# A change to a kernel

A Trainium2 kernel in raw Bass. Each change is traced through the code before it is run; then its result is given, and at the end why.

## The inputs

From the reference program:

~~~python
D_MODEL = 1024
BATCH = 1
SEQ = 512
DEPTH = 1
GDN_HEADS = 8
GDN_DK = 128
GDN_DV = 128
SSD_HEADS = 16
SSD_HEADDIM = 64
SSD_GROUPS = 2
SSD_STATE = 128
CONV_K = 4
CHUNK = 64
D_FF = 2816
FFN_CONV_K = 3
EPS = 1e-6
GDN_QK = GDN_HEADS * GDN_DK
GDN_V = GDN_HEADS * GDN_DV
SSD_D = SSD_HEADS * SSD_HEADDIM
SSD_BC = SSD_GROUPS * SSD_STATE
SSD_HPG = SSD_HEADS // SSD_GROUPS
MIX_WIDTH = GDN_V + SSD_D
GDN_CONV_CH = 2 * GDN_QK + GDN_V
SSD_CONV_CH = SSD_D + 2 * SSD_BC
IN_SPLITS = (GDN_QK, GDN_QK, GDN_V, GDN_V, GDN_HEADS, GDN_HEADS,
             SSD_D, SSD_D, SSD_BC, SSD_BC, SSD_HEADS)
D_IN_PROJ = sum(IN_SPLITS)
DEPTH_2 = 2
Q_BLOCK = 128
NORM_EPS = 1e-6
SB_HEADS = 8
SB_HEAD_DIM = 64
SB_WIDTH = SB_HEADS * SB_HEAD_DIM
POOL_WINDOWS = (2, 4, 8, 16)
POOL_GROUPS = len(POOL_WINDOWS)
POOL_WIDTH = D_MODEL - SB_WIDTH
POOL_GROUP_DIM = POOL_WIDTH // POOL_GROUPS
EVEN_IN_WIDTH = 3 * SB_WIDTH + POOL_WIDTH
EVEN_MIX_WIDTH = SB_WIDTH + POOL_WIDTH
GLA_HEADS = 4
def setup_inputs(seed=0):
    out = dict(first_inputs(seed))
    for name, value in second_inputs(seed + 1).items():
        if name != "x":
            out[name + "_2"] = value
    return out
def setup_inputs(seed=0):
    import zlib
    import numpy as np
    out = dict(_drawn_inputs(seed))
    spreads = {}
    factors = {'ffn_conv_b': 2.775,
     'mix_norm_even_2': 5.283,
     'sb_q_gain_2': 8.0,
     'sb_k_gain_2': 8.0,
     'mix_norm_odd_2': 4.386,
     'gla_b_a_2': 26.933,
     'gla_o_gain_2': 23.639,
     'ffn_norm_2': 4.37,
     'ffn_conv_b_2': 8.0}
    for name, (base, spread) in spreads.items():
        noise = np.random.default_rng([zlib.crc32(name.encode()), seed]).standard_normal(out[name].shape)
        drawn = base * np.exp(spread * noise) if base else spread * noise
        out[name] = __import__('jax').numpy.asarray(drawn.astype(out[name].dtype))
    for name, factor in factors.items():
        out[name] = (out[name] * factor).astype(out[name].dtype)
    return out
~~~

## The kernel

This version passes the check below. Parts that the changes do not touch are left out, as marked.

~~~python
from contextlib import ExitStack
import numpy as np
import concourse.bass as bass
from concourse import mybir
F32 = mybir.dt.float32
F32R = mybir.dt.float32r
ALU = mybir.AluOpType
ACT = mybir.ActivationFunctionType
P = 128
S = 512
D = 1024
KD = D // P
# ... lines 13 to 20 left out
def at(base, i, per):
    return base if i is None else base + per * i
# ... lines 23 to 28 left out
def columns():
    c = Columns()
    for name, n in (("eps", 1), ("g_pre_mix", 8), ("g_post_mix", 8), ("g_pre_ffn", 8), ("g_post_ffn", 8),
# ... lines 32 to 34 left out
                    ("rows", 48), ("pool_count", 64)):
        c.add(name, n)
    return c
def program(nc, x_in, w8, w11, par_in, cst_in, small_in, out, plan):
    cols = columns()
    ctx = ExitStack()
    with ctx:
# ... lines 42 to 125 left out
        def split_hi(act, u, i, per, kt, first=None, behind=SPLIT):
            hi = whi[u % SPLIT] if first is None else first[0]
            act.wait_ge(raw_in[u % RAW], at(16 * (u // RAW + 1), i, 16 * per // RAW))
            if u >= SPLIT and first is None:
                act.wait_ge(unit_done, at(u - behind + 1, i, per))
            nc.scalar.activation(hi[:, 0:kt * P], raw[u % RAW][:, 0:kt * P], ACT.Copy).then_inc(w_hi_ready, 1)
        def split_lo(dve, u, i, per, kt, first=None, behind=SPLIT):
            hi, lo = (whi[u % SPLIT], wlo[u % SPLIT]) if first is None else first
# ... lines 134 to 151 left out
        def fan(pe, c, hi, lo, ready, after=None):
            u0, n = c["u"], c["fan"]
            w = [c["first"][j] if j < 2 else (whi[(u0 + j) % SPLIT], wlo[(u0 + j) % SPLIT]) for j in range(n)]
# ... lines 155 to 166 left out
        def multiply(pe, u, t, i, per, per_t, kt, hi, lo, start=True, stop=True, ready=None, part=None, c=None):
# ... lines 168 to 220 left out
        def later_act(act, c, gain, made):
# ... lines 222 to 225 left out
            next_splits(split_hi, act, c["next"])
# ... lines 227 to 247 left out
        def tail_act(act, c, gain, made):
            ahead_act(act, c, gain, made, KD - 1)
            last_splits(split_hi, act, c["next"]["u"] + 1, 3, KD, c["next"]["first"])
            next_splits(split_hi, act, c["next"])
# ... lines 252 to 285 left out
        def post_dve(dve, c, y, gain, later, later_gain):
# ... lines 287 to 298 left out
            next_splits(split_lo, dve, later["next"])
# ... lines 300 to 306 left out
        def up_act(act, c):
            u0, t0, p0 = c["u"], c["t"], c["pair"]
            def body(g, i):
                def n(base, per):
                    return at(base + per * g, i, per)
# ... lines 312 to 333 left out
        def up_dve(dve, c):
            u0, t0 = c["u"], c["t"]
            def body(g, i):
                def n(base, per):
                    return at(base + per * g, i, per)
# ... lines 339 to 354 left out
        def up_pool(pool, c):
            t0, p0 = c["t"], c["pair"]
            def body(g, i):
                def n(base, per):
                    return at(base + per * g, i, per)
# ... lines 360 to 386 left out
        def back_pe(pe, c, kt, units, hi, lo, ready, square=False, first=None):
            u0, t0 = c["u"], c["t"]
            per = 4 // units
            def body(g, i):
                for j in range(4):
# ... lines 392 to 397 left out
                    if first and g == 0 and j == 0:
                        first()
# ... lines 400 to 468 left out
        def gla_act(act, c):
            u0, t0 = c["u"], c["t"]
            def read(j, out, func=ACT.Copy, scale=1.0, rows=P):
# ... lines 472 to 475 left out
                nc.scalar.activation(out, accum(c, j)[0:rows, :], func, scale=scale).then_inc(acc_read, 1)
# ... lines 477 to 490 left out
            read(0, gla_low[0:16, :], rows=16)
# ... lines 492 to 703 left out
        def span(kb):
            return slice(kb * P, S)
# ... lines 706 to 883 left out
        def sb_pe(pe, c):
# ... lines 885 to 899 left out
            def scores(h):
                i, r = h // 2, slice(HD * (h % 2), HD * (h % 2) + HD)
# ... lines 902 to 931 left out
            def values(i):
# ... lines 933 to 935 left out
                for kb in range(4):
                    for j in range(2):
                        h, r = 2 * i + j, slice(HD * j, HD * j + HD)
# ... lines 939 to 977 left out
        NC, NH = S // P, 8
# ... lines 979 to 1003 left out
        def head_of(table, cols_, base, h):
            v = table[:, base:base + NC * cols_].rearrange("p (c n) -> p c n", c=NC)
# ... lines 1006 to 1013 left out
        def tables_act(act):
            nc.scalar.activation(t_neg[:, :], col("rows", 24, 24), ACT.Exp).then_inc(a_steps, 1)
# ... lines 1016 to 1032 left out
        def tables_dve(dve):
# ... lines 1034 to 1036 left out
            nc.vector.tensor_tensor(arg[:, :, 8:32], ps[:, :, 8:32],
                                    col("rows", 0, 24).unsqueeze(1).to_broadcast([P, NC, 24]), ALU.add).then_inc(a_dve, 1)
# ... lines 1039 to 1064 left out
            return place(name, n * S, FREE + k * TILE)
        c_tap, c_step, c_silu = sem("l_tap_ready"), sem("l_conv_step"), sem("l_silu_ready")
        def tap_act(act, c, cv):
            nc.scalar.activation(cv.out, acc[(c["t"] + cv.unit) % 2][:, :], ACT.Identity, scale=par[:, cv.col + 3:cv.col + 4],
                                 bias=par[:, cv.col + 4:cv.col + 5]).then_inc(c_tap, 1)
        def tap_dve(dve, c, cv, b):
            a, o = acc[(c["t"] + cv.unit) % 2], cv.out
            if b == 1:
                dve.wait_ge(c_tap, cv.m + 1)
            else:
                dve.wait_ge(c_step, 2 * cv.m + b - 1)
            nc.vector.scalar_tensor_tensor(out=o[:, b:S], in0=a[:, 0:S - b], scalar=par[:, cv.col + 3 - b:cv.col + 4 - b],
                                           in1=o[:, b:S], op0=ALU.mult, op1=ALU.add
                                           ).then_inc(acc_read if b == 3 else c_step, 1)
        class Conv:
            def __init__(self, out, unit, col0, m):
                self.out, self.unit, self.col, self.m = out, unit, col0, m
        AM, QK, QD, KN = (at_tile("l_" + n, 8 + 8 * k, 8) for k, n in enumerate(("am", "qk", "qd", "kn")))
        conv_q, conv_k = [at_tile(f"l_q{j}", 40 + j) for j in range(2)], [at_tile(f"l_k{j}", 42 + j) for j in range(2)]
        l_sq, l_rs = [at_tile(f"l_sq{j}", 44 + j) for j in range(2)], [at_tile(f"l_rs{j}", 46 + j) for j in range(2)]
        l_qn, l_gb, l_e, l_eu, l_eg = (at_tile("l_" + n, 3 + k) for k, n in enumerate(("qn", "gb", "e", "eu", "eg")))
        l_blk, l_tmp, l_inv = at_tile("l_blk", 0, 2), at_tile("l_tmp", 2), small
        conv_v, l_z = at_tile("l_v", 40), [at_tile(f"l_z{j}", 42 + 2 * j) for j in range(2)]
        l_xt = [at_tile(f"l_xt{j}", k) for j, k in enumerate((45, 41, 43))]
        l_x, l_m, l_yt, l_small, l_t, l_vb, l_kd = (at_tile("l_" + n, k) for n, k in (
            ("x", 46), ("m", 47), ("yt", 5), ("small", 6), ("t", 7), ("vb", 3), ("kd", 4)))
        l_ors = place("l_ors", S, tab0 + (664 * 4 + LINE - 1) // LINE * LINE)
        l_r, l_state = l_small[:, 0:P], l_small[:, 3 * P:4 * P]
        l_vn = [l_small[:, P:2 * P], l_small[:, 2 * P:3 * P]]
        PLANE = P * P + P
        a_dram = nc.dram_tensor("a_dram", [NH, NC * PLANE], F32, kind="Internal")
        x_dram, xt_dram = (nc.dram_tensor(n, [NH, NC * PLANE], F32, kind="Internal") for n in ("x_dram", "xt_dram"))
        def dram_head(t, h):
# ... lines 1098 to 1104 stand in the diff
            return Conv(conv_k[h % 2][:, :], 2 + 2 * h, cols.start["conv"] + 15 * h + 5, 2 * h + 1)
        def v_conv(h):
            return Conv(conv_v[:, :], 17 + 2 * h, cols.start["conv"] + 15 * h + 10, 2 * NH + h)
        def s_conv(j):
            return Conv(tile(conv_out, j), 33 + j, cols.start["ssd_conv"] + 5 * j, 3 * NH + j)
        s_step, s_sq, s_rs, s_e, s_egb = (sem("l_" + n) for n in (
            "prep_act_step", "qk_squared", "qk_rs", "decay_ready", "egb_ready"))
        p_sum, p_prod = sem("l_qk_summed"), sem("l_products_done")
        GCB, KK, SCORES = 1, 2, 3
        c_n, c_a, c_qk = (sem("l_" + n) for n in ("qk_normed", "a_ready", "scores_ready"))
        g_gb, g_eu, g_qd = (sem("l_" + n) for n in ("gb_ready", "decay_masked", "qd_ready"))
        a_stored, blk_in, z_filled, x_spread, x_in_ = (sem("l_" + n) for n in (
            "a_stored", "blocks_in", "zeros_stored", "inverses_stored", "x_in"))
        xt_in = [sem(f"l_xt_in{j}") for j in range(3)]
        g_zero, c_inv = sem("l_zero_ready"), sem("l_inverse_step")
        s_v, s_yt, s_vn, s_sqo, s_oln, s_ors = (sem("l_" + n) for n in (
            "v_silu", "yt_copied", "vn_copied", "o_squared", "o_ln", "o_rs"))
        p_vt, p_kt, p_yt, p_xyt, p_xy, p_p1, p_vn, p_s, p_o, p_osum = (sem("l_" + n) for n in (
            "v_turned", "k_turned", "yt_done", "xyt_done", "xy_done", "p1_done", "vn_done", "s_done", "o_done", "o_summed"))
        c_vb, c_kd, c_xt, c_x, c_r, c_st, c_t = (sem("l_" + n) for n in (
            "vb_ready", "kd_ready", "xt_updated", "x_updated", "r_ready", "state_ready", "t_ready"))
        g_m, g_o = sem("l_mask_ready"), sem("l_o_ready")
        def prep_act(act, c):
            u0, t0 = c["u"], c["t"]
            def rms(p, i):
                k = 1 - i
                act.wait_ge(p_sum, 2 * p + k + 1)
                if p:
                    act.wait_ge(c_n, 2 * p - 1 + i)
                nc.scalar.activation(l_rs[k][:, :], bank[k][:, :], ACT.Ln, bias=col("eps")).then_inc(s_step, 1)
                act.wait_ge(s_step, 8 * p + i + 3)
                nc.scalar.activation(l_rs[k][:, :], l_rs[k][:, :], ACT.Exp, scale=-0.5).then_inc(s_rs, 1)
            act.wait_ge(unit_done, u0 + 2)
# ... lines 1138 to 1158 left out
                act.wait_ge(unit_done, u0 + 2 * h + 2)
                if h >= 2:
                    act.wait_ge(c_n, 2 * h - 2)
                tap_act(act, c, q_conv(h) if h < NH else v_conv(0))
                split_hi(act, u0 + 3 + 2 * h, None, 0, KD)
                log_exp(act)
                rms(p, 0)
                rms(p, 1)
                act.wait_ge(p_prod, 3 * p + GCB)
                if p:
                    act.wait_ge(c_a, p)
                    act.wait_ge(g_eu, p)
                else:
                    act.wait_ge(a_steps, 8)
                for k in range(NC):
                    nc.scalar.activation(chunk(l_e, k), chunk(bank[2], k), ACT.Abs,
                                         bias=head_col(t_negsum, 8 * k, p)).then_inc(s_step, 1)
                act.wait_ge(s_step, 8 * p + 8)
                nc.scalar.activation(l_e[:, :], l_e[:, :], ACT.Exp, scale=-1.0).then_inc(s_e, 1)
                if p:
                    act.wait_ge(g_qd, p)
                nc.scalar.activation(l_eg[:, :], bank[2][:, :], ACT.Exp).then_inc(s_egb, 1)
        def decayed_dve(dve, p):
            dve.wait_ge(p_prod, 3 * p + KK)
            dve.wait_ge(s_e, p + 1)
            if p == 0:
                dve.wait_ge(a_steps, 8)
            for k in range(NC):
                last = nc.vector.scalar_tensor_tensor(out=chunk(tile(AM, p), k), in0=chunk(bank[3], k),
                                                      scalar=head_col(t_beta, 8 * k, p), in1=chunk(l_e, k),
                                                      op0=ALU.mult, op1=ALU.mult)
            last.then_inc(c_a, 1)
            dve.wait_ge(p_prod, 3 * p + SCORES)
# ... lines 1192 to 1203 stand in the diff
                if j:
                    dve.wait_ge(c_inv, base + 2 * j)
                nc.vector.tensor_tensor(t, a[:, j + 1:32, j:j + 1].to_broadcast([n, m, j + 1]),
                                        x[:, j:j + 1, 0:j + 1].to_broadcast([n, m, j + 1]), ALU.mult).then_inc(c_inv, 1)
                dve.wait_ge(c_inv, base + 2 * j + 1)
                nc.vector.tensor_tensor(x[:, j + 1:32, 0:j + 1], x[:, j + 1:32, 0:j + 1], t, ALU.subtract).then_inc(c_inv, 1)
# ... lines 1210 to 1216 stand in the diff
            tables_dve(dve)
            for b in (1, 2, 3):
                tap_dve(dve, c, q_conv(0), b)
            split_lo(dve, u0 + 3, None, 0, KD)
            softplus_dve(dve)
            for h in range(1, NH + 1):
                p = h - 1
                for b in (1, 2, 3):
                    tap_dve(dve, c, k_conv(p), b)
                split_lo(dve, u0 + 2 + 2 * h, None, 0, KD)
                if p == 0:
                    beta_exp_dve(dve)
# ... lines 1229 to 1235 stand in the diff
                dve.wait_ge(s_rs, 2 * p + 1)
                nc.vector.tensor_tensor(tile(KN, p), conv_k[p % 2][:, :], l_rs[1][:, :], ALU.mult).then_inc(c_n, 1)
                dve.wait_ge(s_rs, 2 * p + 2)
                if p:
                    dve.wait_ge(p_prod, 3 * (p - 1) + SCORES)
                    dve.wait_ge(g_qd, p)
# ... lines 1242 to 1248 stand in the diff
            nc.gpsimd.tensor_tensor(by_chunk(l_gb), head_of(t_ld, 24, 0, h), each_chunk(ones), ALU.mult).then_inc(g_gb, 1)
        def prep_pool(pool, c):
            nc.gpsimd.memset(l_inv[:, :], 0.0).then_inc(g_zero, 1)
            pool.wait_ge(a_dve, 4)
            decays_pool(pool, 0)
            for p in range(NH):
                pool.wait_ge(s_e, p + 1)
                if p:
                    pool.wait_ge(c_qk, p)
                nc.gpsimd.tensor_tensor(by_chunk(l_eu), by_chunk(l_e), each_chunk(upper), ALU.mult).then_inc(g_eu, 1)
                if p < NH - 1:
                    decays_pool(pool, p + 1)
                pool.wait_ge(s_egb, p + 1)
                pool.wait_ge(c_n, 2 * p + 2)
                nc.gpsimd.tensor_tensor(tile(QD, p), l_qn[:, :], l_eg[:, :], ALU.mult).then_inc(g_qd, 1)
                if p == 2:
                    pool.wait_ge(g_zero, 1)
                    pool.wait_ge(z_filled, 32 * NH)
                    nc.gpsimd.memset(l_inv[:, 0:1024:33], 1.0).then_inc(g_zero, 1)
        def four(out, lhs, rhs):
            for k in range(NC):
                last = nc.tensor.matmul(chunk(out, k), chunk(lhs, k), rhs if rhs is upper else chunk(rhs, k), start=True, stop=True)
            return last
        def products(pe, p):
            pe.wait_ge(c_n, 2 * p + 1)
            if p:
                pe.wait_ge(c_qk, p)
            four(bank[3], tile(KN, p), tile(KN, p)).then_inc(p_prod, 1)
            pe.wait_ge(c_n, 2 * p + 2)
            four(bank[4], tile(KN, p), l_qn).then_inc(p_prod, 1)
        def prep_pe(pe, c):
            def unit(n, part=None):
                multiply(pe, c["u"] + n, c["t"] + n, None, 0, 0, KD, HH, HL, part=part)
# ... lines 1282 to 1333 left out
        def heads_act(act, c):
# ... lines 1335 to 1345 left out
            for h in range(NH):
# ... lines 1347 to 1350 left out
                else:
                    act.wait_ge(x_spread, 32 * NH)
# ... lines 1353 to 1356 left out
                    o_rms_act(act, h - 1)
                if h < NH - 1:
                    yt_act(act, h + 1, 5)
                vn(h, 1)
                if h < NH - 1:
                    v_act(act, c, h + 1)
                vn(h, 2)
                if h < NH - 1:
                    z_act(act, c, h + 1)
                else:
                    act.wait_ge(unit_done, u0 + 35)
                    tap_act(act, c, s_conv(1))
                split_hi(act, u0 + 22 + 2 * h, None, 0, KD)
                if h < NH - 1:
                    yt_act(act, h + 1, 6)
                vn(h, 3)
                if h < NH - 1:
                    log_exp(act)
                act.wait_ge(p_o, h + 1)
                if h:
                    act.wait_ge(g_o, h)
                else:
                    act.wait_ge(g_qd, NH)
                nc.scalar.activation(l_t[:, :], bank[1 + h % 2][:, :], ACT.Square).then_inc(s_sqo, 1)
            act.wait_ge(unit_done, u0 + 36)
            tap_act(act, c, s_conv(2))
            split_hi(act, u0 + 37, None, 0, KD)
            log_exp(act)
            o_rms_act(act, NH - 1)
            for j in range(2):
                s_act(act, c, j)
            act.wait_ge(unit_done, u0 + 37)
            tap_act(act, c, s_conv(3))
# ... lines 1390 to 1396 stand in the diff
                dve.wait_ge(p_kt, h + 1)
                nc.vector.tensor_tensor(by_chunk(l_kd), by_chunk(bank[4]), head_of(t_exp, 24, 192, h), ALU.mult).then_inc(c_kd, 1)
            def vb(h):
                dve.wait_ge(p_vt, h + 1)
                if h == 0:
                    dve.wait_ge(g_qd, NH)
                else:
                    dve.wait_ge(c_r, 3 * h)
                nc.vector.tensor_tensor(by_chunk(l_vb), by_chunk(bank[3]), head_of(t_beta, 8, 0, h), ALU.mult).then_inc(c_vb, 1)
            def update(x, y, l, odd):
                x = half_blocks(x[:, :], l, odd)
                return nc.vector.tensor_tensor(x, x, y[:, 0:S // 2].rearrange("p (m b) -> p m b", b=1 << l), ALU.subtract)
            def xt(h, l):
                dve.wait_ge(p_xyt, 2 * h + l - 4)
                if l == 6:
                    dve.wait_ge(c_xt, 2 * h + 1)
                update(l_xt[h % 3], bank[5], l, 1).then_inc(c_xt, 1)
            def x(h):
                dve.wait_ge(p_xy, h + 1)
                update(l_x, bank[3], 5, 0).then_inc(c_x, 1)
            def state(h, k):
                dve.wait_ge(p_s, 3 * h + k + 1)
                if k == 0:
                    nc.vector.tensor_copy(l_state, bank[0][:, 2 * P:3 * P]).then_inc(c_st, 1)
                else:
                    dve.wait_ge(c_st, 3 * h + k)
                    nc.vector.scalar_tensor_tensor(out=l_state, in0=l_state, scalar=head_col(t_exp, 96 + 24 * k, h),
                                                   in1=bank[0][:, 2 * P:3 * P], op0=ALU.mult, op1=ALU.add).then_inc(c_st, 1)
            def rest(h, k):
                dve.wait_ge(p_p1, 3 * h + k)
                nc.vector.scalar_tensor_tensor(out=l_r, in0=bank[0][:, 0:P], scalar=head_col(t_nbe, 8 * k, h),
                                               in1=chunk(l_vb, k), op0=ALU.mult, op1=ALU.add).then_inc(c_r, 1)
            def normed(h):
                dve.wait_ge(s_ors, h + 1)
                nc.vector.scalar_tensor_tensor(out=l_t[:, :], in0=bank[1 + h % 2][:, :], scalar=col("gdn_norm"), in1=l_ors[:, :],
                                               op0=ALU.mult, op1=ALU.mult).then_inc(c_t, 1)
            decayed_dve(dve, NH - 1)
            dve.wait_ge(a_dve, 5)
# ... lines 1435 to 1444 stand in the diff
                state(h, 0)
                tap_dve(dve, c, cv, 1)
                if h:
                    normed(h - 1)
                rest(h, 1)
                tap_dve(dve, c, cv, 2)
                split_lo(dve, u0 + 21 + 2 * h, None, 0, KD)
                state(h, 1)
                tap_dve(dve, c, cv, 3)
                if more:
                    xt(h + 1, 5)
                rest(h, 2)
# ... lines 1457 to 1463 stand in the diff
                    vb(h + 1)
                else:
# ... lines 1466 to 1478 stand in the diff
            normed(NH - 1)
            for b in (1, 2, 3):
                tap_dve(dve, c, s_conv(3), b)
            split_lo(dve, u0 + 38, None, 0, KD)
        def heads_pool(pool, c):
            def mask(h, l):
                n = 2 * h + l - 5
                if n:
                    pool.wait_ge(p_yt, n)
                else:
                    pool.wait_ge(c_n, 2 * NH)
                pool.wait_ge(c_a, h + 1)
                nc.gpsimd.tensor_tensor(by_chunk(l_m), by_chunk(tile(AM, h)), each_chunk(level[l]), ALU.mult).then_inc(g_m, 1)
            def out(h):
                pool.wait_ge(c_t, h + 1)
# ... lines 1494 to 1503 stand in the diff
                if h < NH - 1:
                    mask(h + 1, 6)
                if h:
                    out(h - 1)
                if h < NH - 2:
                    mask(h + 2, 5)
            out(NH - 1)
        def heads_pe(pe, c):
            def unit(n, part):
                multiply(pe, c["u"] + n, c["t"] + n, None, 0, 0, KD, HH, HL, part=part)
            def blocks(out, lhs, rhs, l, odd):
                for k in range(NC):
                    last = nc.tensor.matmul(out[:, 64 * k:64 * k + 64].rearrange("p (m b) -> p m b", b=1 << l),
                                            chunk(lhs, k), half_blocks(chunk(rhs, k), l, odd), start=True, stop=True)
                return last
            def turn_k(h):
                if h:
                    pe.wait_ge(s_yt, 2 * h + 2)
                else:
                    pe.wait_ge(c_qk, NH)
                turn(pe, bank[4], tile(KN, h)).then_inc(p_kt, 1)
            def turn_v(h):
                pe.wait_ge(s_v, h + 1)
                if h:
                    pe.wait_ge(c_x, h + 1)
                else:
                    pe.wait_ge(c_a, NH)
                turn(pe, bank[3], conv_v).then_inc(p_vt, 1)
            def level_yt(h, l):
                pe.wait_ge(g_m, 2 * h + l - 4)
                if l == 5:
                    pe.wait_ge(xt_in[h % 3], 16 * (h // 3 + 1))
# ... lines 1536 to 1593 left out
                unit(a, 0)
                outputs(h, 0)
                if more:
                    level_yt(h + 1, 5)
                old_values(h, 1)
                unit(a, 1)
                new_values(h, 1)
                unit(a, 2)
                outputs(h, 1)
                if more:
                    level_xy(h + 1, 5)
                old_values(h, 2)
                unit(a, 3)
                new_values(h, 2)
                unit(b, 0)
                outputs(h, 2)
                if more:
                    level_yt(h + 1, 6)
                    turn_v(h + 1)
                old_values(h, 3)
                unit(b, 1)
                new_values(h, 3)
                unit(b, 2)
                outputs(h, 3)
                if more:
                    level_xy(h + 1, 6)
                    turn_k(h + 1)
                unit(b, 3)
                pe.wait_ge(s_sqo, h + 1)
                if more:
                    pe.wait_ge(c_vb, h + 2)
                nc.tensor.matmul(bank[3][:, :], ones, l_t[:, :], start=True, stop=True).then_inc(p_osum, 1)
            multiply(pe, c["u"] + 36, c["t"] + 36, None, 0, 0, KD, HH, HL)
# ... lines 1627 to 1646 stand in the diff
                elif h:
                    sp.wait_ge(c_n, 2 * NH)
                else:
                    sp.wait_ge(p_sum, 2 * NH)
                sp.dma_start(l_xt[h % 3][:, :].rearrange("p (c n) -> p c n", c=NC), dram_head(xt_dram, h)).then_inc(xt_in[h % 3], 16)
            def load_x(h):
                if h:
                    sp.wait_ge(p_xyt, 2 * h)
                else:
                    sp.wait_ge(c_n, 2 * NH)
                sp.dma_start(l_x[:, :].rearrange("p (c n) -> p c n", c=NC), dram_head(x_dram, h)).then_inc(x_in_, 16)
            for n, k in enumerate(place_of):
                u = c["u"] + n
                if u >= RAW:
                    sp.wait_ge(w_lo_ready, u - RAW + 1)
                sp.dma_start(raw[u % RAW][:, 0:KD * P], w8[c["w8"] + k:c["w8"] + k + 1, :, :].rearrange(
                    "a p c -> p (a c)")).then_inc(raw_in[u % RAW], 16)
                if n == 6:
                    sp.wait_ge(g_zero, 1)
# ... lines 1666 to 1672 stand in the diff
                    load_xt(0)
# ... lines 1674 to 1691 stand in the diff
                [tile(x_second, k) for k in range(4)]]
        sd_z, sd_btok, sd_xdt, sd_cbm, sd_xdd, sd_ytok, sd_t, sd_st = (at_tile("sd_" + n, k, m) for n, k, m in (
            ("z", 12, 4), ("btok", 16, 1), ("xdt", 17, 4), ("cbm", 25, 1), ("xdd", 26, 1), ("ytok", 27, 1), ("t", 28, 1),
            ("st", 29, 1)))
        sd_u, sd_e, sd_sq = ([at_tile(f"sd_{n}{j}", k + j) for j in range(2)] for n, k in (("u", 21), ("e", 23), ("sq", 30)))
        sd_sq += [at_tile(f"sd_sq{j}", 15 + j) for j in (2, 3)]
        d_u, d_xdd, d_scaled = sem("ssd_u_ready"), sem("ssd_xdd_ready"), sem("ssd_state_scaled")
        d_bt, d_cb, d_d, d_xt, d_yo, d_yd, d_s, d_yt, d_sum = (sem("ssd_" + n) for n in (
            "b_turned", "cb_done", "decay_done", "x_turned", "yoff_done", "ydiag_done", "state_done", "y_turned", "sum_done"))
        d_e, d_sq, d_ln, d_rs, d_zs = (sem("ssd_" + n) for n in ("exp_ready", "sq_ready", "ln_ready", "rs_ready", "z_silu"))
        d_btok, d_cbm, d_xdt, d_g, d_t, d_ytok, d_st, d_yf, d_yg, d_o = (sem("ssd_" + n) for n in (
            "btok_ready", "cbm_ready", "xdt_ready", "g_ready", "t_ready", "ytok_ready", "state_ready", "yf_ready",
            "gated", "o_ready"))
        def of_heads(table, col0, heads_, width):
            return table[:, col0:col0 + heads_].unsqueeze(2).to_broadcast([P, heads_, width])
        def by_head(t, heads_=8):
            return t[:, :].rearrange("p (h n) -> p h n", h=heads_)
        REST = [(sd_x[0][2], 4), (sd_x[0][3], 5)] + [(tile(sd_z, k), None) for k in range(4)] + [
            (sd_b[1], 6), (sd_c[1], 7)] + [(sd_x[1][k], 8 + k) for k in range(4)] + [
            (tile(sd_z, k), None) for k in range(4)]
        def unit_counts(c, k):
            return c["u"] + 37 + k, c["t"] + 37 + k, 24 + (REST[k][1] or 0)
        def rest_act(act, c, k):
            u, t, m = unit_counts(c, k)
            act.wait_ge(unit_done, u + 1)
            split_hi(act, u + 2, None, 0, KD)
            if REST[k][1]:
                w = cols.start["ssd_conv"] + 5 * REST[k][1]
                nc.scalar.activation(REST[k][0][:, :], acc[t % 2][:, :], ACT.Identity, scale=par[:, w + 3:w + 4],
                                     bias=par[:, w + 4:w + 5]).then_inc(c_tap, 1)
        def rest_dve(dve, c, k):
            u, t, m = unit_counts(c, k)
            o, a = REST[k][0], acc[t % 2]
# ... lines 1725 to 1741 left out
        def rest_pe(pe, c, k, part=None):
            u, t, _ = unit_counts(c, k)
            multiply(pe, u, t, None, 0, 0, KD, HH, HL, part=part)
        def ssd_act(act, c):
# ... lines 1746 to 1751 left out
            def chunks(g, first):
                log_exp(act)
                decays(4 * g)
                for k in range(NC):
                    if k < NC - 1:
                        decays(4 * g + k + 1)
                    rest_act(act, c, first + k)
# ... lines 1759 to 1762 left out
                for k in range(NC):
                    rest_silu(act, c, first + k, d_zs)
# ... lines 1765 to 1803 left out
        def ssd_dve(dve, c):
# ... lines 1805 to 1819 left out
            def chunks(g, first):
                masked(g, 0)
                steps(g, 0)
                for k in range(NC):
# ... lines 1824 to 1848 left out
                    rest_dve(dve, c, first + k)
# ... lines 1850 to 1918 left out
                            nc.gpsimd.tensor_tensor(by_head(sd_st), by_head(sd_st),
                                                    of_heads(t_exp, 96 + 24 * k + 8 + 8 * g, 8, 64), ALU.mult).then_inc(d_scaled, 1)
                    elif g == 0:
                        u_of(1, 0)
        def ssd_sums(pe, g):
            for k in range(4):
                pe.wait_ge(d_sq, 4 * g + k + 1)
                nc.tensor.matmul(bank[3][:, :], ones, sd_sq[k][:, :], start=k == 0, stop=k == 3).then_inc(d_sum, 1)
        def ssd_pe(pe, c):
            def decays(g, k):
                n = 4 * g + k
                for q in range(2):
                    pe.wait_ge(d_u, 2 * n + q + 1)
                    if n:
                        pe.wait_ge(d_e, 2 * (n - 1) + q + 1)
                    for j in range(4):
                        last = nc.tensor.matmul(chunk(bank[q], j), chunk(sd_u[q], j), upper, start=True, stop=True)
                    last.then_inc(d_d, 1)
            def start(g):
                pe.wait_ge(c_silu, 2 + 6 * g)
                if g:
                    pe.wait_ge(d_ytok, 4 * g)
                    pe.wait_ge(d_yf, 4 * g)
                turn(pe, bank[4], sd_b[g]).then_inc(d_bt, 1)
                for k in range(NC):
                    last = nc.tensor.matmul(chunk(bank[5], k), chunk(sd_b[g], k), chunk(sd_c[g], k), start=True, stop=True)
                last.then_inc(d_cb, 1)
                decays(g, 0)
            def chunks(g, first):
                for k in range(NC):
                    n = 4 * g + k
                    if k:
                        pe.wait_ge(d_st, 3 * g + k)
# ... lines 1952 to 1957 stand in the diff
                    for j in range(4):
                        last = nc.tensor.transpose(chunk(bank[2], j), chunk(sd_x[g][j], k), ident)
                    last.then_inc(d_xt, 1)
# ... lines 1961 to 1967 stand in the diff
                        nc.tensor.matmul(bank[3][:, :], chunk(sd_c[g], k), sd_st[:, :], start=True, stop=True).then_inc(d_yo, 1)
                    pe.wait_ge(d_xdt, n + 1)
                    pe.wait_ge(d_g, 2 * n + 2)
                    pe.wait_ge(d_btok, g + 1)
                    if n:
                        pe.wait_ge(d_ytok, n)
                    for j in range(8):
                        last = nc.tensor.matmul(bank[4][:, 64 * j:64 * j + 64], chunk(sd_e[j // 4], j % 4),
                                                tile(sd_xdt, k)[:, 64 * j:64 * j + 64], start=True, stop=True)
                    last.then_inc(d_yd, 1)
                    if k < NC - 1:
# ... lines 1979 to 1985 stand in the diff
                        last = nc.tensor.transpose(chunk(bank[5], j), chunk(sd_ytok, j), ident)
                    last.then_inc(d_yt, 1)
            rest_pe(pe, c, 0)
            rest_pe(pe, c, 1)
            start(0)
            chunks(0, 2)
            rest_pe(pe, c, 6)
            rest_pe(pe, c, 7)
            ssd_sums(pe, 0)
            for k in range(8, 11):
                rest_pe(pe, c, k)
            start(1)
            rest_pe(pe, c, 11)
            chunks(1, 12)
        MIX = [(m, 0) for m in range(4)] + [(m, 1) for m in range(4)] + [(m, h) for m in range(4, KD) for h in range(2)]
        total1 = place("total1", S, FREE + 22 * TILE)
        def mix_acc(c, k):
            return bank[k - 1] if k in (2, 3) else acc[(c["t"] + k) % 2]
        def mix_act(act, c):
            log_exp(act)
            for m, (k, h) in enumerate(MIX):
                u = c["u"] + m
                act.wait_ge(unit_done, u + 1)
                if h:
                    square(act, c, mix_acc(c, k)[:, :], k, sq1, total1)
                if m in (0, 1):
                    pass
                elif m < len(MIX) - 2:
                    split_hi(act, u + 2, None, 0, KD)
                else:
                    last_splits(split_hi, act, u + 2, m - len(MIX) + 4, KD, c["next_first"])
        def mix_dve(dve, c):
# ... lines 2018 to 2080 left out
        for at_, (kind, arg) in enumerate(plan):
            c = dict(n)
            if kind in SPARE:
                at0 = 8 * FIRST[plan[at_ - 2]]
                c["fan"] = 3 if plan[at_ - 1][0] == "post" else 2
                c["spare"], c["first"] = [bank[b] for b in SPARE[kind]], first_weights[at0]
                stages[-2][2]["next_first"] = first_weights[at0]
                n["norm"]["next"] = c
# ... lines 2089 to 2194 left out
        def _(dve):
            dve.wait_ge(params_in, 32)
            split_lo(dve, 0, None, 0, KD)
            for kind, arg, c, more in stages:
# ... lines 2199 to 2201 left out
                elif kind == "later":
                    later_low(dve, c, arg, KD - 1)
                    last_splits(split_lo, dve, c["next"]["u"] + 1, 3, KD, c["next"]["first"])
                    next_splits(split_lo, dve, c["next"])
# ... lines 2206 to 2286 left out
def kernel(**a):
# ... lines 2288 to 2313 left out
    put("rows", np.tile(np.concatenate([a[n] for n in ("gdn_dt_bias", "ssd_dt_bias", "gdn_a_log", "ssd_a_log")]), (P, 1)))
# ... lines 2315 to 2321 left out
    first = [np.concatenate([b_a, a_a, dt_s, np.zeros((D, P - 32), np.float32)], axis=1)]
    first += [tile_of(w, h) for h in range(8) for w in (q, k, v, z)]
    for g in range(2):
        first += [tile_of(b_s, g), tile_of(c_s, g)] + [tile_of(w, 4 * g + j) for w in (x_s, z_s) for j in range(4)]
# ... lines 2326 to 2330 left out
    w8 = [np.concatenate(first, axis=1), a["w_out"], pairs(a["w_up"]), np.concatenate(even, axis=1), even_out,
# ... lines 2332 to 2344 left out
~~~

## The check

Each version is built for the chip and then run in the instruction-level simulator with its race detector on. The run must end, and the outputs must be finite and agree with the reference within bounds. A version can fail by a data race, a semaphore race, a deadlock, NaN or inf, wrong values, a read of memory that it has not written, or a refusal by the build. The simulator fills memory that was never written with NaN and refuses most reads of bytes that still belong to an earlier tile.

## Change 1, to the kernel above

~~~diff
--- before.py
+++ after.py
@@ -1098,7 +1098,12 @@
             return bass.AP(t, h * NC * PLANE, [[P, P], [PLANE, NC], [1, P]])
         def dram_blocks(t, h):
             return bass.AP(t, h * NC * PLANE, [[PLANE // 4, 16], [P, 32], [1, 32]])
-        FIRST_BATCH = 4
+        BATCHES = ((0, 1, 2), (3, 4, 5), (6, 7))
+        BATCH_AT = (0, 64, 0)
+        def batch_rows(batch):
+            return slice(BATCH_AT[batch], BATCH_AT[batch] + 16 * len(BATCHES[batch]))
+        def heads_until(batch):
+            return BATCHES[batch][-1] + 1
         def q_conv(h):
             return Conv(conv_q[h % 2][:, :], 1 + 2 * h, cols.start["conv"] + 15 * h, 2 * h)
         def k_conv(h):
@@ -1192,12 +1197,12 @@
             dve.wait_ge(g_eu, p + 1)
             nc.vector.tensor_tensor(tile(QK, p), bank[4][:, :], l_eu[:, :], ALU.mult).then_inc(c_qk, 1)
         def inverse_dve(dve, batch, j0, j1):
-            n, rows, base = 16 * FIRST_BATCH, slice(0, 16 * FIRST_BATCH), 63 * batch
+            n, rows, base = 16 * len(BATCHES[batch]), batch_rows(batch), 63 * batch
             a = l_blk[rows, :].rearrange("p (i j) -> p i j", j=32)
             x = l_inv[rows, :].rearrange("p (i j) -> p i j", j=32)
             if j0 == 0:
-                dve.wait_ge(blk_in, 16 * FIRST_BATCH * (batch + 1))
-                dve.wait_ge(g_zero, 2 + 2 * batch)
+                dve.wait_ge(blk_in, 16 * heads_until(batch))
+                dve.wait_ge(g_zero, 4 if batch == 2 else 2)
             for j in range(j0, j1):
                 m = 31 - j
                 t = l_tmp[rows, 0:m * (j + 1)].rearrange("p (i c) -> p i c", c=j + 1)
@@ -1210,7 +1215,8 @@
             if j1 == 31:
                 dve.wait_ge(c_inv, base + 62)
                 nc.vector.tensor_copy(a, x.rearrange("p i j -> p j i")).then_inc(c_inv, 1)
-        INVERSE_A = {(5, 1): (0, 4), (6, 0): (4, 8), (6, 1): (8, 12), (7, 0): (12, 15), (7, 1): (15, 19), (8, 0): (19, 31)}
+        INVERSE_A = {(4, 1): (0, 0, 4), (5, 0): (0, 4, 8), (5, 1): (0, 8, 11), (6, 0): (0, 11, 14), (6, 1): (0, 14, 17),
+                     (7, 0): (0, 17, 20), (7, 1): (0, 20, 25), (8, 0): (0, 25, 31), (8, 1): (1, 0, 5)}
         def prep_dve(dve, c):
             u0 = c["u"]
             split_lo(dve, u0 + 2, None, 0, KD)
@@ -1229,7 +1235,7 @@
                 else:
                     decayed_dve(dve, p - 1)
                 if (h, 0) in INVERSE_A:
-                    inverse_dve(dve, 0, *INVERSE_A[h, 0])
+                    inverse_dve(dve, *INVERSE_A[h, 0])
                 for b in (1, 2, 3):
                     tap_dve(dve, c, q_conv(h) if h < NH else v_conv(0), b)
                 split_lo(dve, u0 + 3 + 2 * h, None, 0, KD)
@@ -1242,7 +1248,7 @@
                 nc.vector.scalar_tensor_tensor(out=l_qn[:, :], in0=conv_q[p % 2][:, :], scalar=P ** -0.5, in1=l_rs[0][:, :],
                                                op0=ALU.mult, op1=ALU.mult).then_inc(c_n, 1)
                 if (h, 1) in INVERSE_A:
-                    inverse_dve(dve, 0, *INVERSE_A[h, 1])
+                    inverse_dve(dve, *INVERSE_A[h, 1])
         def decays_pool(pool, h):
             if h:
                 pool.wait_ge(p_prod, 3 * (h - 1) + GCB)
@@ -1390,7 +1396,9 @@
             split_hi(act, u0 + 38, None, 0, KD)
             for j in (2, 3):
                 s_act(act, c, j)
-        INVERSE_B = {0: ((3, 7), (7, 11), (11, 15)), 1: ((15, 18), (18, 22), (22, 26)), 2: ((26, 31),)}
+        INVERSE_B = {0: ((1, 12, 15), (1, 15, 19), (1, 19, 23)), 1: ((1, 23, 27), (1, 27, 31), (2, 0, 5)),
+                     2: ((2, 5, 8), (2, 8, 12), (2, 12, 15)), 3: ((2, 15, 18), (2, 18, 22), (2, 22, 25)),
+                     4: ((2, 25, 31), None, None)}
         def heads_dve(dve, c):
             u0 = c["u"]
             def kd(h):
@@ -1435,10 +1443,11 @@
             split_lo(dve, u0 + 20, None, 0, KD)
             kd(0)
             vb(0)
+            inverse_dve(dve, 1, 5, 9)
             xt(0, 5)
             x(0)
             xt(0, 6)
-            inverse_dve(dve, 1, 0, 3)
+            inverse_dve(dve, 1, 9, 12)
             for h in range(NH):
                 more = h < NH - 1
                 cv = v_conv(h + 1) if more else s_conv(0)
@@ -1457,7 +1466,7 @@
                 if more:
                     x(h + 1)
                 if h in INVERSE_B:
-                    inverse_dve(dve, 1, *INVERSE_B[h][0])
+                    inverse_dve(dve, *INVERSE_B[h][0])
                 state(h, 2)
                 rest(h, 3)
                 if more:
@@ -1466,13 +1475,13 @@
                     for b in (1, 2, 3):
                         tap_dve(dve, c, s_conv(1), b)
                 split_lo(dve, u0 + 22 + 2 * h, None, 0, KD)
-                if h < 2:
-                    inverse_dve(dve, 1, *INVERSE_B[h][1])
+                if h < 4:
+                    inverse_dve(dve, *INVERSE_B[h][1])
                 if more:
                     xt(h + 1, 6)
                     kd(h + 1)
-                if h < 2:
-                    inverse_dve(dve, 1, *INVERSE_B[h][2])
+                if h < 4:
+                    inverse_dve(dve, *INVERSE_B[h][2])
             for b in (1, 2, 3):
                 tap_dve(dve, c, s_conv(2), b)
             split_lo(dve, u0 + 37, None, 0, KD)
@@ -1494,10 +1503,10 @@
                 pool.wait_ge(acc_read, c["t"] + 18 + 2 * h + 1)
                 nc.gpsimd.tensor_tensor(tile(O, h), l_t[:, :], l_z[h % 2][:, :], ALU.mult).then_inc(g_o, 1)
             mask(0, 5)
-            pool.wait_ge(x_spread, 32 * FIRST_BATCH)
-            nc.gpsimd.memset(l_inv[:, :], 0.0).then_inc(g_zero, 1)
+            pool.wait_ge(x_spread, 32 * heads_until(0))
+            nc.gpsimd.memset(l_inv[batch_rows(2), :], 0.0).then_inc(g_zero, 1)
             pool.wait_ge(g_zero, 3)
-            nc.gpsimd.memset(l_inv[:, 0:1024:33], 1.0).then_inc(g_zero, 1)
+            nc.gpsimd.memset(l_inv[batch_rows(2), 0:1024:33], 1.0).then_inc(g_zero, 1)
             mask(0, 6)
             mask(1, 5)
             for h in range(NH):
@@ -1627,20 +1636,22 @@
         def load_l1(sp, c):
             place_of = [0] + [4 * h + j for h in range(NH) for j in (1, 2)] + [3, 4, 7] + [
                 4 * h + j for k in range(NH - 2) for h, j in ((k + 1, 4), (k + 2, 3))] + [4 * (NH - 1) + 4] + list(range(33, 53))
+            def block_rows(h):
+                batch = next(b for b in range(3) if h in BATCHES[b])
+                first = BATCH_AT[batch] + 16 * BATCHES[batch].index(h)
+                return slice(first, first + 16)
             def store_a(h):
                 sp.wait_ge(c_a, h + 1)
                 sp.dma_start(dram_head(a_dram, h), tile(AM, h).rearrange("p (c n) -> p c n", c=NC)).then_inc(a_stored, 16)
                 sp.wait_ge(a_stored, 16 * (h + 1))
-                j = h % FIRST_BATCH
-                sp.dma_start(l_blk[16 * j:16 * j + 16, :], dram_blocks(a_dram, h)).then_inc(blk_in, 16)
+                sp.dma_start(l_blk[block_rows(h), :], dram_blocks(a_dram, h)).then_inc(blk_in, 16)
             def spread(batch):
                 sp.wait_ge(c_inv, 63 * (batch + 1))
                 sp.wait_ge(z_filled, 32 * NH)
-                for j in range(FIRST_BATCH):
-                    h, rows = FIRST_BATCH * batch + j, slice(16 * j, 16 * j + 16)
-                    sp.dma_start(dram_blocks(xt_dram, h), l_blk[rows, :]).then_inc(x_spread, 16)
-                    sp.dma_start(dram_blocks(x_dram, h), l_inv[rows, :]).then_inc(x_spread, 16)
-                sp.wait_ge(x_spread, 32 * FIRST_BATCH * (batch + 1))
+                for h in BATCHES[batch]:
+                    sp.dma_start(dram_blocks(xt_dram, h), l_blk[block_rows(h), :]).then_inc(x_spread, 16)
+                    sp.dma_start(dram_blocks(x_dram, h), l_inv[block_rows(h), :]).then_inc(x_spread, 16)
+                sp.wait_ge(x_spread, 32 * heads_until(batch))
             def load_xt(h):
                 if h >= 3:
                     sp.wait_ge(p_vn, 4 * (h - 3) + 4)
@@ -1666,7 +1677,7 @@
                     for t in (x_dram, xt_dram):
                         for h in range(NH):
                             sp.dma_start(dram_head(t, h), l_inv[:, 0:S].rearrange("p (c n) -> p c n", c=NC)).then_inc(z_filled, 16)
-                if n in (10, 12, 14, 16):
+                if n in range(10, 21, 2):
                     store_a((n - 10) // 2)
                 if n == 22:
                     spread(0)
@@ -1674,18 +1685,22 @@
                     load_x(0)
                     load_xt(1)
                     load_xt(2)
-                    for h in range(FIRST_BATCH, NH - 1):
-                        store_a(h)
+                    store_a(NH - 2)
                 if n == 24:
                     store_a(NH - 1)
                 if n in range(24, 37, 2):
                     h = (n - 24) // 2
-                    load_x(h + 1)
                     if h == 2:
                         spread(1)
-                        load_xt(4)
-                    if h + 3 < NH and h != 1:
-                        load_xt(h + 3)
+                        load_xt(3)
+                    if h == 5:
+                        spread(2)
+                        load_xt(6)
+                    if h == 6:
+                        load_xt(7)
+                    load_x(h + 1)
+                    if h in (2, 3):
+                        load_xt(h + 2)
         x_rest, b_c, x_second = at_tile("sd_x_rest", 4, 2), at_tile("sd_b_c", 6, 2), at_tile("sd_x_second", 8, 4)
         sd_b, sd_c = [tile(conv_out, 0), tile(b_c, 0)], [tile(conv_out, 1), tile(b_c, 1)]
         sd_x = [[tile(conv_out, 2), tile(conv_out, 3), tile(x_rest, 0), tile(x_rest, 1)],
@@ -1952,6 +1967,8 @@
                     else:
                         rest_pe(pe, c, first, 0)
                         rest_pe(pe, c, first, 1)
+                        if g:
+                            rest_pe(pe, c, first, 2)
                         pe.wait_ge(c_silu, 6 + 6 * g)
                         if g:
                             pe.wait_ge(d_xdt, 4)
@@ -1961,7 +1978,10 @@
                     if k:
                         rest_pe(pe, c, first + k, 0)
                         rest_pe(pe, c, first + k, 1)
-                    rest_pe(pe, c, first + k, 2)
+                    if k or g == 0:
+                        rest_pe(pe, c, first + k, 2)
+                    if k == 0:
+                        rest_pe(pe, c, first, 3)
                     if k:
                         if n > 1:
                             pe.wait_ge(d_t, 3 * g + k - 1)
@@ -1979,7 +1999,8 @@
                         pe.wait_ge(d_xdd, 3 * g + k + 1)
                         nc.tensor.matmul(bank[2][:, :], chunk(sd_btok, k), sd_xdd[:, :], start=True, stop=True).then_inc(d_s, 1)
                         decays(g, k + 1)
-                    rest_pe(pe, c, first + k, 3)
+                    if k:
+                        rest_pe(pe, c, first + k, 3)
                     pe.wait_ge(d_ytok, n + 1)
                     pe.wait_ge(d_yf, n) if n else pe.wait_ge(d_cbm, 1)
                     for j in range(4):
~~~

### Trace

1. The diff, in order.
- `BATCHES` has heads 0-2, 3-5 and 6-7; `BATCH_AT` puts them at partitions 0, 64 and 0 of `l_blk` and `l_inv`.
- `inverse_dve` takes rows and `base = 63 * batch` per batch, waits `blk_in` for 48, 96 or 128, and `g_zero` for 2, 2 or 4.
- `INVERSE_A`, `INVERSE_B` and `heads_dve` reschedule the inverse steps.
- `heads_pool` refills only rows 0:32 of `l_inv`, after `x_spread` 96.
- `load_l1` moves `store_a` of heads 4 and 5 to n = 18 and 20, so that heads 0-5 are stored at n = 10 to 20; head 6 stays at n = 22 and head 7 at n = 24. It spreads three batches and reorders `load_xt` and `load_x`.
- `chunks` in `ssd_pe` moves parts 2 and 3 of `rest_pe` at k = 0.

2. Rows. Batch 0 covers 0:48, batch 1 covers 64:112, batch 2 covers 0:32. The operands of each DVE op in `inverse_dve` share one start, 0 or 64, so no two inputs start in different quadrants. `block_rows`: head 3 goes to 64:80, head 5 to 96:112, head 6 to 0:16, head 7 to 16:32. All agree with `batch_rows`.

3. Step coverage.
- Batch 0: 0-4-8-11-14-17-20-25-31.
- Batch 1: 0-5, 5-9, 9-12, 12-15-19-23-27-31.
- Batch 2: 0-5-8-12-15-18-22-25-31.
Each batch makes 62 increments plus one for the final copy, 63 in all, so bases 0, 63 and 126 are right provided batches never interleave. They do not: batch 0 ends at (8, 0), batch 1 starts at (8, 1), and batch 2 starts in the slot after (1, 27, 31). The `None` entries at h = 4 are guarded by `if h < 4`.

4. Diagonal and zeros. Prep zeroes all of `l_inv` and sets the strided ones on all partitions, giving `g_zero` 2; rows 64:112 are thus ready for batch 1. Rows 0:32 are rewritten after `x_spread` 96, all six DMAs of batch 0. `spread(1)` comes later on SP and `spread(0)` ends with a full wait, so 96 is an unambiguous count. Batch 2 waits for 4.

5. `blk_in` for batch 0: can head 3's load stand in for head 2's at the wait for 48? At h = 4 DVE runs `decayed_dve(dve, p - 1)` with p = 3, so `c_a` reaches 3; then (4, 1) waits. Head 3's `store_a` needs `c_a` 4, which DVE produces at h = 5, behind that wait. The line `sp.wait_ge(c_a, h + 1)` orders it.

6. `blk_in` for batch 1: can head 6's load stand in for head 5's at the wait for 96? The wait is at (8, 1). At h = 8, p = 7, `decayed_dve(dve, 6)` has already run, so `c_a` is 7 before this wait. The `c_a` guard that closed step 5 is therefore open for head 6.

7. What else holds `store_a(NH - 2)`? On SP at n = 22 it follows `spread(0)`, `load_xt(0)`, `load_x(0)`, `load_xt(1)` and `load_xt(2)`. Their waits:
- `spread(0)`: `c_inv` 63, given at (8, 0), `z_filled` 256, and its own `x_spread` 96.
- `load_xt(0)`: `p_sum` 16.
- `load_x(0)`, `load_xt(1)`, `load_xt(2)`: `c_n` 16.
`c_n` 16 is incremented by the `l_qn` op of h = 8, immediately before `inverse_dve(dve, 1, 0, 5)`. No SP wait names anything DVE does after it. SP may thus issue head 6's store and its `blk_in` load while DVE still stands at `dve.wait_ge(blk_in, 96)`.

8. Does anything order head 5's block load before head 6's? `store_a(5)` at n = 20 issues `l_blk[96:112]` with `.then_inc(blk_in, 16)`, and SP never waits on `blk_in`. `sp.wait_ge(a_stored, 16 * (h + 1))` covers the DRAM stores, not the block loads. Both loads are on SP's queue, but the Trainium skill's DMA page says completion is not FIFO per issuing engine, and that two DMAs in flight on one semaphore can pass a wait before the earlier one has landed. So 96 can be met by heads 0-4 plus a mixture of increments from heads 5 and 6. Much time usually separates the two loads, so values may well come out right, yet no edge closes it. Before the change, the first wait for 64 had only heads 0-3 ahead of it, and the second counted all eight heads.

9. Batch 2's wait for 128 counts all eight loads; it cannot be met by a substitute.

10. `l_blk` reuse. Head 6 writes rows 0:16 after `spread(0)` waited `x_spread` 96, so the stores reading those rows are done. Head 7 follows at n = 24. `spread(1)` reads 64:112 while DVE works on 0:32; these are disjoint.

11. `load_xt` order. `load_xt(3)` at n = 28 waits `p_vn` 4, `load_xt(6)` at n = 34 waits 16, `load_xt(7)` at n = 36 waits 20. Could the late `load_xt(7)` deadlock? PE at h = 6 needs it in `level_yt(7, 5)`, before `old_values(6, 1)`, which DVE's `rest(6, 1)` needs. By then DVE has split through u0+32, so `w_lo_ready` stands 33 above the base. SP at n = 36 needs 37 - RAW, so RAW must be at least 4. n = 28 and n = 34 give the same bound. The older `load_x(h + 1)` needed RAW of at least 3, and `16 * per // RAW` with `per` of 4 suits only divisors, which points to 4. RAW's definition is left out; no cycle is shown.

12. `spread(2)` at n = 34 needs `c_inv` 189, reached in DVE's h = 4 first slot, which is fed by earlier raw loads. It precedes `load_xt(6)` and `load_x(6)`, used in PE's h = 5. `load_xt(3)` likewise follows `spread(1)`.

13. `rest_pe` at k = 0. For g = 1 the sequence is parts 0, 1, 2, then the `c_silu` and `d_xdt` waits, then part 3; for g = 0 parts 2 and 3 follow the transposes. Parts stay in order 0 to 3, once each. Part 3 now precedes `decays(g, 1)`, which brings `unit_done` earlier. The body of `multiply` is left out, but the first part already stood at its place.

14. Weighing. Rows, counts, refill and load order hold on the printed lines. The one fault is step 6 to 8: the DVE wait on `blk_in` for 96 is not ordered against head 6's increment, and head 5's completion is not ordered before it. This is a semaphore race that a race detector would be expected to name even where timing favours correct values. A possible data race on `l_blk` rows 96:112 is its consequence. The forecast is a semaphore race at `blk_in`.

Verdict before the run: it fails with a semaphore race (chance of passing: 24 in 100).

### Result

The version passed the check. It also gave the right result on a Trainium2 chip.

## Why change 1 passed

A near version failed with a data race:

~~~text
RaceCondition: Single-core race (core 0)
WRITE(xt_dram) without proper synchronization with prior op READ(xt_dram) that updates l_xt_in1 to 32, but this WRITE only waited on l_xt_in1 >= 16. Both are SDMA packets (numbered per (queue, engine) ring, over the whole run, in the order their producers registered them): prior is packets on HWDGE queue of SP (qSPDynamicHW) engines 0,1,2,3,4,5,6,7,8,9,10,11,12,13,14,15 (#77 on engine 0); current is packets on HWDGE queue of SP (qSPDynamicHW) engines 0,1,2,3,4,5,6,7,8,9,10,11,12,13,14,15 (#82 on engine 0): the two DMAs spray these bytes over their engines differently (or the simulator does not [cut]
[cut]
~~~

From that version to this one:

~~~diff
--- before.py
+++ after.py
@@ -1697,7 +1697,9 @@
                         spread(2)
                         load_xt(6)
+                    if h == 6:
+                        load_xt(7)
                     load_x(h + 1)
-                    if 0 < h < NH - 3 and h + 3 not in (3, 6):
-                        load_xt(h + 3)
+                    if h in (2, 3):
+                        load_xt(h + 2)
         x_rest, b_c, x_second = at_tile("sd_x_rest", 4, 2), at_tile("sd_b_c", 6, 2), at_tile("sd_x_second", 8, 4)
         sd_b, sd_c = [tile(conv_out, 0), tile(b_c, 0)], [tile(conv_out, 1), tile(b_c, 1)]
~~~

The place most easily broken is the order of `spread(batch)`, which writes `xt_dram`, and `load_xt(h)`, which reads it. `xt_in[h % 3]` gives index 1 to heads 1, 4 and 7, so the read that takes `l_xt_in1` to 32 is `load_xt(4)`. In the near version, `if 0 < h < NH - 3 and h + 3 not in (3, 6)` issued it at h = 1, n = 26. Head 4 is stored only by `spread(1)` at h = 2, n = 28. The racing WRITE is therefore that store: in `load_l1` only the zero fill at n = 6 and `spread(1)` write head 4's part of `xt_dram`, and the fill comes before the read. The read would also have fetched the zero fill rather than head 4's inverse. The same line put `load_xt(7)` at h = 4, before `spread(2)` at h = 5.

Now `if h in (2, 3): load_xt(h + 2)` loads heads 4 and 5 after `spread(1)`, and `if h == 6: load_xt(7)` follows `spread(2)`. Each spread ends with `sp.wait_ge(x_spread, 32 * heads_until(batch))`, so the blocks have landed before a load is issued.

The `blk_in` count holds too. Head 6's block load is issued only after `sp.wait_ge(a_stored, 16 * (h + 1))`, for a store queued on SP behind head 5's block load. Both have k = 16. The Trainium skill's DMA page says the semaphore increment lands only after every earlier write from that SDMA engine. Head 5's data and increments have therefore landed.

The trace in hindsight. Step 8 went wrong. It said `sp.wait_ge(a_stored, 16 * (h + 1))` "covers the DRAM stores, not the block loads", and took "completion is not FIFO per issuing engine" as the whole rule. That warning on the DMA page concerns a later DMA using fewer engines, such as k = 1 after k = 16. The engine counts were never worked out. `dram_blocks` has an outer count of 16 and `block_rows` 16 partitions, so k is 16; the `a_dram` store has 128 outer on both sides, so k is 16 as well. The strongly ordered increments of head 6's store thus come after head 5's load on every engine, and SP waits for all of them before head 6's block load. `spread(0)`'s `x_spread` wait gives the same order earlier. The last sentence of step 7 misleads for the same reason: `blk_in` has reached 96 before head 6's block load is issued, so the wait for 96 can no longer be short of head 5.

Step 14's semaphore race, and its data race on rows 96:112, fall with this. Step 12 compared heads 3 and 6 with their spreads but not heads 4, 5 and 7; the near version failed at head 4 and also loaded head 7 too early.

To carry over. When a batch split moves DMA loads around the stores they read, match every head's load with the spread that writes it. Before calling a shared DMA count open, work out k for both DMAs and see whether a full wait on a later DMA of the same queue covers all the engines of the earlier one.
